# A change to a kernel

A Trainium2 kernel in raw Bass. Each change is traced through the code before it is run; then its result is given, and at the end why.

## The inputs

From the reference program:

~~~python
D_MODEL = 1024
BATCH = 1
SEQ = 1024
DEPTH = 2
CHUNK = 64
N_MIXERS = 2
EPS = 1e-6
RET_HEADS = 4
RET_QK_DIM = D_MODEL // RET_HEADS
RET_V_DIM = 2 * D_MODEL // RET_HEADS
RET_QK_WIDTH = RET_HEADS * RET_QK_DIM
RET_WIDTH = RET_HEADS * RET_V_DIM
ROPE_BASE = 10000.0
ATT_HEADS = 16
ATT_HEAD_DIM = 2 * D_MODEL // ATT_HEADS
ATT_WIDTH = ATT_HEADS * ATT_HEAD_DIM
LEFT_CHUNKS = 8
BAND = (LEFT_CHUNKS + 1) * CHUNK
MAX_REL = 2 * CHUNK
N_RET_LAYERS = (DEPTH + 1) // 2
N_ATT_LAYERS = DEPTH // 2
DEPTH_2 = 1
POOL_WINDOWS = (2, 4, 8, 16)
POOL_WIDTH = D_MODEL // 2
POOL_GROUP = POOL_WIDTH // len(POOL_WINDOWS)
N_HEADS = 8
QK_NOPE = 64
QK_ROPE = 32
QK_HEAD = QK_NOPE + QK_ROPE
V_HEAD = 64
ATTN_WIDTH = N_HEADS * V_HEAD
Q_LORA = D_MODEL // 4
KV_LORA = D_MODEL // 8
MIX_WIDTH = POOL_WIDTH + ATTN_WIDTH
IN_SPLITS = (POOL_WIDTH, POOL_WIDTH, Q_LORA, KV_LORA, QK_ROPE, ATTN_WIDTH)
IN_WIDTH = sum(IN_SPLITS)
ROPE_THETA = 10000.0
Q_BLOCK = 128
def setup_inputs(seed=0):
    out = dict(first_inputs(seed))
    for name, value in second_inputs(seed + 1).items():
        if name != "x":
            out[name + "_2"] = value
    return out
def setup_inputs(seed=0):
    import zlib
    import numpy as np
    out = dict(_drawn_inputs(seed))
    spreads = {}
    factors = {'att_q_g': 8.0,
     'att_k_g': 8.0,
     'att_rel_bias': 2.772,
     'ada_b_2': 6.256,
     'norm_g_2': 6.959,
     'pool_scale_2': 8.0,
     'g_q_lat_2': 8.0,
     'w_uq_2': 5.587,
     'g_kv_lat_2': 8.0,
     'g_qnorm_2': 8.0,
     'g_knorm_2': 8.0}
    for name, (base, spread) in spreads.items():
        noise = np.random.default_rng([zlib.crc32(name.encode()), seed]).standard_normal(out[name].shape)
        drawn = base * np.exp(spread * noise) if base else spread * noise
        out[name] = __import__('jax').numpy.asarray(drawn.astype(out[name].dtype))
    for name, factor in factors.items():
        out[name] = (out[name] * factor).astype(out[name].dtype)
    return out
~~~

## The kernel

This version passes the check below. Parts that the changes do not touch are left out, as marked.

~~~python
from contextlib import ExitStack
import math
import numpy as np
import concourse.bass as bass
from concourse import mybir
F32 = mybir.dt.float32
F32R = mybir.dt.float32r
I32 = mybir.dt.int32
ALU = mybir.AluOpType
ACT = mybir.ActivationFunctionType
AX = mybir.AxisListType
P = 128
D = 1024
S = 1024
NT = S // P
# ... lines 16 to 30 left out
LH, LQK, LNOPE, LROPE, LV = 8, 96, 64, 32, 64
QLAT, KVLAT = 256, 128
LATW = QLAT + KVLAT + LROPE
HR = LROPE // 2
# ... lines 35 to 96 left out
def build_program(nc, t):
    with ExitStack() as ctx:
# ... lines 99 to 122 left out
        def place(name, at, shape, dt=F32):
            size = 4 * int(np.prod(shape[1:]))
            assert at * 1024 + size <= ARENA * 1024, (name, at, size)
            with ExitStack() as own:
                if at:
                    own.enter_context(nc.sbuf_tensor(f"below_{name}", [P, int(at * 256)], F32))
                return own.enter_context(nc.sbuf_tensor(name, shape, dt))
# ... lines 130 to 143 left out
        ang = place("ang", 186, [P, S])
        turns = place("turns", 190, [P, S])
        ada_c = place("ada_c", 164, [P, ADA, 512])
        acc = place("acc", 182, [P, 512])
        m_rowbuf = place("m_rowbuf", 184, [P, 512])
        u_sq = place("u_sq", 196, [P, 1024])
        gate = place("gate", 196, [P, D])
        o_tmp = place("o_tmp", 200, [P, 2, 512])
        cos = place("cos", 196, [P, S])
        sin = place("sin", 200, [P, S])
        r_q = [place(f"r_q{n}", at, [P, 2, S]) for n, at in enumerate((164, 96))]
        r_k = [place(f"r_k{n}", at, [P, 2, S]) for n, at in enumerate((172, 104))]
        r_v = [place(f"r_v{n}", 32 + 16 * n, [P, NT, 512]) for n in range(2)]
        r_g = [place(f"r_g{a}", 64 * a, [P, RH, 4, 512]) for a in range(2)]
        r_olo = [place(f"r_olo{a}", 64 * a, [P, RH, 4, 512], F32R) for a in range(2)]
        r_ohi = [place(f"r_ohi{a}", (32, 96)[a], [P, RH, 4, 512], F32R) for a in range(2)]
        r_s = place("r_s", 112, [P, 2, S])
        r_tmp = place("r_tmp", 180, [P, 2, S])
        r_decay = [place(f"r_decay{n}", at, [P, NT * P]) for n, at in enumerate((188, 120))]
        r_junk = place("r_junk", 124, [P, 512])
        a_at = (164, 96, 108, 52)
        a_q = [place(f"a_q{n}", at, [P, NT, P]) for n, at in enumerate(a_at)]
        a_k = [place(f"a_k{n}", at + 4, [P, NT, P]) for n, at in enumerate(a_at)]
        a_v = [place(f"a_v{n}", at + 8, [P, NT, P]) for n, at in enumerate(a_at)]
        a_g = [place(f"a_g{a}", 64 * a, [P, AH, 512]) for a in range(2)]
        a_olo = [place(f"a_olo{a}", 64 * a, [P, AH, 512], F32R) for a in range(2)]
        a_ohi = [place(f"a_ohi{a}", (32, 96)[a], [P, AH, 512], F32R) for a in range(2)]
        a_p = place("a_p", 176, [P, 3, BANDW])
        a_pT = place("a_pT", 184, [P, 2, BANDW])
        a_bias = place("a_bias", 189, [P, 2, BANDW])
        l_lat = place("l_lat", 164, [P, NT, LATW])
        l_u = place("l_u", 177, [P, 4, PADW])
        l_sum = place("l_sum", 193.25, [P, 2, PADW])
        l_pw = place("l_pw", 201.5, [P, 4, P])
        l_edge = place("l_edge", 203.5, [P, 4, 2, 8])
        l_e8 = place("l_e8", 203.75, [P, 2, 8])
        cos2 = place("cos2", 0, [P, NT, HR])
        sin2 = place("sin2", 0.5, [P, NT, HR])
        l_fr = place("l_fr", 1, [P, 3, NT, HR])
        l_qlhi = place("l_qlhi", 96, [P, 2, S], F32R)
        l_qllo = place("l_qllo", 104, [P, 2, S], F32R)
        l_klhi = place("l_klhi", 4, [P, S], F32R)
        l_kllo = place("l_kllo", 8, [P, S], F32R)
# ... lines 187 to 193 stand in the diff
        l_o = [place(f"l_o{a}", 64 + 16 * a, [P, KD, 512]) for a in range(2)]
        l_olo = [place(f"l_olo{a}", 64 + 16 * a, [P, KD, 512], F32R) for a in range(2)]
        l_ohi = [place(f"l_ohi{a}", 96 + 16 * a, [P, KD, 512], F32R) for a in range(2)]
        l_t = [[[place(f"l_t{n}{k}{low}", 96 + 16 * n + 8 * k + 4 * low, [P, NT, P], F32R) for low in range(2)]
                for k in range(2)] for n in range(2)]
        l_p = place("l_p", 48, [P, 3, S])
        l_pT = [[[place(f"l_pT{low}{n}{c}", at, [P, 4, 2 * P], F32R) for c, at in enumerate(row)]
                 for n, row in enumerate(rows)] for low, rows in enumerate((((144, 148), (152, 156)), ((160, 60), (196, 200))))]
        l_half = place("l_half", 136 + 2 * ((OUT[2, 0] + 3) % RING), [P, 512])
        raw_mix = [place(f"raw_mix{j}", 4 * j, [P, 1024]) for j in range(4)]
        sb("arena", [P, ARENA * 256])
        ld = [sem(f"raw_in{j}") for j in range(5)]
        w_rounded, w_split, w_used = sem("w_rounded"), sem("w_split"), sem("w_used")
        sums_done = sem("sums_done")
        m1s_done = sem("m1s_done")
        ev = sem("ev")
        p_silu, p_unit = sem("p_silu"), sem("p_unit")
        u_sums, u_roots = sem("u_sums"), sem("u_roots")
        chain = sem("chain")
        stored = {c: sem(f"stored_{c}") for c in QUADS}
        const_in, pos_in, late_in = sem("const_in"), sem("pos_in"), sem("late_in")
        c_ready, dve_init = sem("c_ready"), sem("dve_init")
        ada_in = [[sem(f"ada_in{n}{c}") for c in range(3)] for n in range(4)]
        first_acc = sem("first_acc")
        cols_done, cols_ready = sem("cols_done"), sem("cols_ready")
        cols_in = sem("cols_in")
        rope_reduced, rope_tables = sem("rope_reduced"), sem("rope_tables")
        m_in, m_acc, m_red, m_row, m_st = (
            sem(n) for n in ("m_in", "m_acc", "m_red", "m_row", "m_st"))
        x_got = [sem(f"x_got{n}") for n in range(4)]
        x1_got = [sem(f"x1_got{n}") for n in range(4)]
        n_sq, n_root, n_rr, n_xn = (sem(n) for n in ("n_sq", "n_root", "n_rr", "n_xn"))
        n_turned, n_act, n_dve = sem("n_turned"), sem("n_act"), sem("n_dve")
        x_sums, x_round, x_split = sem("x_sums"), sem("x_round"), sem("x_split")
        o_round, o_split = sem("o_round"), sem("o_split")
        o_done, o_free, o_x = sem("o_done"), sem("o_free"), sem("o_x")
        gate_in = sem("gate_in")
        x_saved = [sem(f"x_saved{n}") for n in range(4)]
        rqk_in = [sem(f"rqk_in{n}") for n in range(2)]
        rv_in = [sem(f"rv_in{n}") for n in range(2)]
        rg_in = [sem(f"rg_in{n}") for n in range(RH)]
        rd_in = [sem(f"rd_in{n}") for n in range(2)]
        r_rope, r_sdone, r_sready, r_odone, r_sq, r_root, r_rinv, r_gated, r_turned, r_evac = (
# ... lines 237 to 245 left out
        (l_pads, l_sums, l_roots, l_latok, l_diff, l_ydone, l_yready, l_lturned, l_lhi, l_llo, l_rcopied,
         l_updone, l_upfree, l_sq, l_rr, l_qdone, l_kdone, l_kchain, l_sdone, l_max, l_neg, l_exp, l_rinv, l_prob,
         l_vhi, l_vfree, l_phi, l_half_ok, l_headhi, l_pdone, l_pevac, l_odone, l_gated) = (
            sem(n) for n in ("l_pads", "l_sums", "l_roots", "l_latok", "l_diff", "l_ydone", "l_yready",
                             "l_lturned", "l_lhi", "l_llo", "l_rcopied", "l_updone", "l_upfree", "l_sq", "l_rr",
                             "l_qdone", "l_kdone", "l_kchain", "l_sdone", "l_max", "l_neg", "l_exp", "l_rinv",
# ... lines 252 to 300 left out
                if ring is w_lo:
                    return up_lo[kind[1] // 2][:, kind[1] % 2]
                return (w_hi if kind[1] < 4 else w_lo)[:, n % RING]
            if kind[0] == "P":
                nw = BLOCKS[kind[1]][3]
                return ring[:, n % RING].rearrange("p (k n) -> p k n", k=2)[:, :, 0:nw]
            return ring[:, n % RING]
        def out_rows(l, pair):
            half = PAIRS[l] // 2
            c, k = divmod(2 * pair, half)
            c %= 2
            if l == 0:
                return 32 * (k // 4) + 24 + 4 * c + k % 4
            if l == 1:
                return ATT0 + 40 * (k // 4) + 32 + 4 * c + k % 4
            return MIX0 + 40 + 8 * c + k
        def o_tiles(tensors, l, a, k, b):
            if l == 0:
                return tensors[a][:, k // 4, b, (k % 4) * P:(k % 4 + 1) * P]
            return tensors[a][:, k, b * P:(b + 1) * P]
        def o_pair(tensors, l, a, kp):
            if l == 0:
                return tensors[a][:, kp // 2, :, (kp % 2) * 256:(kp % 2) * 256 + 256]
            return tensors[a][:, 2 * kp:2 * kp + 2, :]
        o_raw = {0: r_g, 1: a_g, 2: l_o}
        o_hi = {0: r_ohi, 1: a_ohi, 2: l_ohi}
        o_lo = {0: r_olo, 1: a_olo, 2: l_olo}
        O_SPLITS = {0: 0, 1: 16, 2: 32}
        def o_split_count(l, a, kp):
            return O_SPLITS[l] + a * (PAIRS[l] // 4) + kp + 1
        def head_unit(heads, h, k):
            return k if h == 0 else (NT + 2) * (h - 1) + 2 + TURN_AT[heads][k] + k + 1
        def prob_unit(heads, e):
            h, i = divmod(e, NT)
            return (NT + 2) * h + 2 + i + (sum(i > at for at in TURN_AT[heads]) if h + 1 < heads else 0)
        def a_unit(h, k):
            return head_unit(AH, h, k)
        def a_prob_unit(e):
            return prob_unit(AH, e)
        l_tables_ = l_tables[:, :].rearrange("p (s e c m n) -> p s e c m n", s=2, e=2, c=2, m=NT)
        l_square = [l_squares[:, n, 0:LH * LQK] for n in range(2)]
        qk_stats = st[:, 0:2 * NT * LH].rearrange("p (s m h) -> p s m h", s=2, m=NT)
        DVE_SCALED = 4
# ... lines 344 to 355 stand in the diff
            return 2 * ((n + 3) % 4)
        def l_head_bank(n):
            bank = 6 if n == 1 else 4
            return psf[0:LQK, bank * 512:bank * 512 + S].rearrange("p (m n) -> p m n", m=NT)
        def l_rows(h):
            return slice(LV * (h % 2), LV * (h % 2) + LV)
        def a_tile(e):
            return e // NT, ORDER[e % NT]
        block = ctx.enter_context(nc.Block())
        @block.sync
        def _(sp):
            def load_raw(j, s):
                k0, nw = (4 if j in (R21, R22) else 0), BLOCKS[s][3]
                c0 = nw if j in (R12, R22) else 0
                w0 = BLOCKS[s][0] + k0
                sp.dma_start(raw_quad(j, s), t["w"][w0:w0 + 4, :, c0:c0 + nw].rearrange("k p n -> p k n"))\
                    .then_inc(ld[j], 16)
            def load_pair(l, p):
                j, _ = raw_pair(l, p)
                w0 = out_rows(l, p)
                sp.dma_start((raw_mix if l == 2 else raw)[j][:, :].rearrange("p (k n) -> p k n", k=2),
                             t["w"][w0:w0 + 2].rearrange("k p n -> p k n")).then_inc(ld[j], 16)
            def load_up(p):
                j, w0 = (R11, R12, R22)[p], MIX0 + 32 + (4, 0, 2)[p]
                sp.dma_start(raw[j][:, :].rearrange("p (k n) -> p k n", k=2),
                             t["w"][w0:w0 + 2].rearrange("k p n -> p k n")).then_inc(ld[j], 16)
            def next_pair(l, p):
                sp.wait_ge(w_split, OUT[l, 0] + 2 * (p - 4) + 2)
                load_pair(l, p)
            def store(s, quad):
                n = SILU.index(s) if s in SILU else UNIT.index(s) if s in UNIT else None
                kind = BLOCKS[s][2]
                if kind == "silu":
                    sp.wait_ge(p_silu, 4 * n + QUADS.index(quad) + 1)
                elif kind == "unit":
                    sp.wait_ge(p_unit, 4 * n + QUADS.index(quad) + 1)
                else:
                    sp.wait_ge(ev, evicted(s, quad))
                a, c = int(quad[1]) - 1, int(quad[2]) - 1
                buf = quad_tile(quads[quad], s)
                if BLOCKS[s][1] == "F":
                    rows, columns = slice(256 * c, 256 * c + 256), slice(512 * a, 512 * a + 512)
                    src = buf
                else:
                    nw = BLOCKS[s][3]
                    rows, columns = slice(512 * a, 512 * a + 512), slice(nw * c, nw * c + nw)
                    src = quads[quad][:, 0:4 * nw].rearrange("p (b n) -> p b n", b=4)
                sp.dma_start(rows_of(s)[rows, columns].rearrange("(b p) n -> p b n", p=P), src)\
# ... lines 404 to 415 left out
            def x_load(l, a, b):
                src = t["x"] if l == 0 else t["res"]
                m = 4 * a + b
                sp.dma_start(x_in[:, b], src[m * P:(m + 1) * P, :]).then_inc(x_got[b], 16)
# ... lines 420 to 622 left out
                sp.wait_ge(a_odone, NT * AH)
                out_loads(1, FIRST_BLOCK[2] if LAST > 1 else None)
            if LAST > 1:
                def l_second():
                    in_memory(LAT)
                    sp.dma_start(l_lat[:, :, :], rows_of(LAT).rearrange("(m p) n -> p m n", p=P)).then_inc(l_latin, 16)
                def l_first():
                    in_memory(LU)
                    sp.wait_ge(n_turned, 48)
                    for n in range(4):
                        sp.dma_start(l_u[:, n, PAD:PAD + S], rows_of(LU)[n * P:(n + 1) * P, :]).then_inc(l_uin[n], 16)
                    sp.dma_start(l_pw[:, :, :], t["pool_w"]).then_inc(l_consts, 16)
                    sp.dma_start(l_edge[:, :, :, :], t["edge"]).then_inc(l_consts, 16)
                    sp.dma_start(st[:, 184:192].bitcast(I32), t["pos2"]).then_inc(l_consts, 16)
                    sp.dma_start(qk_rows[:, 0], t["g_qnorm"][LNOPE:].partition_broadcast(P)).then_inc(l_consts, 16)
                    sp.dma_start(qk_rows[:, 1], t["g_knorm"][LNOPE:].partition_broadcast(P)).then_inc(l_consts, 16)
                def l_after(i):
                    sp.wait_ge(w_used, product_end(31, i))
                    if i == 0:
                        sp.dma_start(cos2[:, :, :], t["inv2"].partition_broadcast(P)).then_inc(l_consts, 16)
                    if i == 5:
                        in_memory(LGP)
                        for a in range(2):
                            sp.dma_start(l_o[a][:, 0:4], rows_of(LGP)[:, 512 * a:512 * a + 512].rearrange(
                                "(g p) n -> p g n", p=P)).then_inc(l_gpin, 16)
                    if i == 6:
                        in_memory(LGA)
                        for a in range(2):
                            sp.dma_start(l_o[a][:, 4:8], rows_of(LGA)[:, 512 * a:512 * a + 512].rearrange(
                                "(g p) n -> p g n", p=P)).then_inc(l_gain, 16)
                projections(2, {29: l_first, 30: l_second}, l_after)
                sp.wait_ge(l_pdone, 2 * head_unit(LH, LH - 1, 0) + 2)
                for n in range(4):
                    load_pair(2, n)
                sp.wait_ge(l_odone, NT * LH // 2)
                gate_load(2)
                out_loads(2, None)
            sp.wait_ge(m_st, 16 * (14 if LAST else 9))
            for b in range(4):
                sp.wait_ge(x_saved[b], 16 * 2 * (LAST + 1))
        @block.gpsimd
        def _(pool):
            def low(n):
# ... lines 666 to 693 stand in the diff
                        pool.tensor_tensor(l_p[:, e % 3], l_p[:, e % 3],
                                           st[:, 136 + e % 4:137 + e % 4].to_broadcast([P, S]), ALU.mult)\
                            .then_inc(l_prob, 1)
                        if 57 <= e < 60:
                            low(n + e - 57)
                    pool.wait_ge(l_gated, 2 * LH)
                if LAST < 2 or not OUT[2, 0] <= n < OUT[2, 0] + 3:
                    low(n)
        @block.tensor
        def _(pe):
            def product(out, a_hi_, a_lo_, b_hi_, b_lo_, first, last):
                pe.matmul(out, a_hi_, b_hi_, start=first, stop=False, skip_group_check=True)
                pe.matmul(out, a_hi_, b_lo_, start=False, stop=False, skip_group_check=True)
                return pe.matmul(out, a_lo_, b_hi_, start=False, stop=last, skip_group_check=True)
            def turn_half(l, a, tiles):
                pe.wait_ge(n_xn, 8 * l + 4 * a + 4)
                for k in tiles:
                    if k >= 4:
                        turned_evac(pe, l, a, k - 4)
                    for b in range(4):
                        tr = pe.transpose(ps[:, 4 + k % 4, b * P:(b + 1) * P], xn[:, b, k * P:(k + 1) * P],
                                          ident[:, :])
                    tr.then_inc(n_turned, 1)
            def bank_wait(s, i):
                if i < 4 and s > 0:
                    pe.wait_ge(ev, evicted(s - 1, ("c21", "u2", "c12", "v")[i]))
                if i < 2 and s in FIRST_BLOCK[1:3]:
                    pe.wait_ge(o_free, 16 * FIRST_BLOCK.index(s) - 4)
                if i == 1 and s - 1 in ADA_BLOCKS:
                    pe.wait_ge(m_row, ADA_BLOCKS.index(s - 1) + 1)
                if i == 4:
                    pe.wait_ge(m1s_done, s + 1)
                if i > 4:
                    pe.wait_ge(ev, evicted(s, "c11" if i == 5 else "u3"))
            def block_product(l, s, i):
                v = VARIANTS[i]
                kind, nw = BLOCKS[s][1], BLOCKS[s][3]
                out = product_banks(s, i)
                bank_wait(s, i)
                for j in range(2):
                    n = PRODUCT[s, i] + j
                    pe.wait_ge(w_split, n + 1)
                    if s == FIRST_BLOCK[l]:
# ... lines 737 to 937 left out
            if LAST > 1:
                projections(2)
                pe.wait_ge(ev, evicted(31, "c21"))
                pe.wait_ge(l_latok, 2)
                for n in range(3):
                    if n == 2:
                        pe.wait_ge(ev, evicted(31, "c12"))
                    for m in range(NT):
                        c = (n + 2) % 3
                        tr = pe.transpose(psf[:, n * 1024 + m * P:][:, 0:P], l_lat[:, m, c * P:(c + 1) * P],
                                          ident[:, :])
                    tr.then_inc(l_lturned, 1)
                for n in range(4):
                    if n == 0:
                        pe.wait_ge(l_diff, 4)
                        pe.wait_ge(l_consts, 16 * 6)
                    else:
                        pe.wait_ge(l_llo, n)
                    for a in range(2):
                        pe.matmul(ps[:, y_bank(n) + a], l_pw[:, n], l_u[:, n, PAD + 512 * a:PAD + 512 * a + 512],
                                  start=True, stop=True).then_inc(l_ydone, 1)
                for u in range(2 * NT):
                    if u < 4:
                        pe.wait_ge(l_llo, max(1, u))
                        pe.wait_ge(l_yready, 2 * u + 2)
                    elif u < NT + 4:
                        pe.wait_ge(l_vfree, u - 3)
                    else:
                        pe.wait_ge(l_upfree, u - 3 - NT)
                    if u in (0, NT):
                        pe.wait_ge(w_split, UP[1 if u == 0 else 5] + 1)
                    bank, tok = up_bank(u), slice((u % NT) * P, (u % NT + 1) * P)
                    for c in range(2):
                        if u < NT:
                            n = UP[c]
                            mm = product(ps[:, bank + c], l_klhi[:, tok], l_kllo[:, tok], w_ring(w_hi, n),
                                         w_ring(w_lo, n), True, True)
                        else:
                            for k in range(2):
                                n = UP[2 + 2 * c + k]
                                mm = product(ps[:, bank + c, 0:384], l_qlhi[:, k, tok], l_qllo[:, k, tok],
                                             w_ring(w_hi, n)[:, 0:384], w_ring(w_lo, n)[:, 0:384], k == 0, k == 1)
                    if u == 2 * NT - 1:
                        mm.then_inc(w_used, 6)
# ... lines 982 to 988 stand in the diff
                    if n > 1:
                        pe.wait_ge(l_pevac, 2 * n)
                    for m in range(NT):
                        tr = pe.transpose(l_head_bank(n)[:, m], (l_k if k else l_q)[:, m, h * LQK:(h + 1) * LQK],
                                          ident[:, :])
                    tr.then_inc(l_pdone, 2)
                def l_scores(e):
                    h, i = divmod(e, NT)
                    if i == 0:
                        pe.wait_ge(l_pevac, 2 * head_unit(LH, h, 1) + 2)
                    if e >= 2:
                        pe.wait_ge(l_exp, e - 1)
                    (q_hi, q_lo), (k_hi, k_lo) = l_t[h % 2]
                    for c in range(2):
                        keys = slice(4 * c, 4 * c + 4)
                        mm = product(ps[:, 2 * (e % 2) + c].rearrange("p (m n) -> p m n", m=4), q_hi[0:LQK, i],
                                     q_lo[0:LQK, i], k_hi[0:LQK, keys], k_lo[0:LQK, keys], True, True)
                    mm.then_inc(l_sdone, 1)
                def l_turn(e):
                    pe.wait_ge(l_prob, e + 1)
                    for c in range(2):
                        pe.wait_ge(l_pevac, 2 * prob_unit(LH, e) + c - 1)
                        for n in range(4 * c, 4 * c + 4):
                            tr = pe.transpose(psf[:, 4 * 512 + n * P:][:, 0:P], l_p[:, e % 3, n * P:(n + 1) * P],
                                              ident[:, :])
                        tr.then_inc(l_pdone, 1)
                def l_values(pair):
                    h, i = divmod(2 * pair, NT)
                    pe.wait_ge(l_pevac, 2 * prob_unit(LH, 2 * pair + 1) + 2)
                    if h and i % 4 == 0:
                        pe.wait_ge(l_gated, 2 * h - 1 + i // 4)
                    out = ps[:, 6 + i // 4, (i % 4) * P:(i % 4 + 2) * P]
                    for n in range(NT):
                        for low in range(2):
                            mm = pe.matmul(out, l_v[:, n, h].rearrange("p e n -> p (e n)"), l_pT[low][pair % 2][n // 4][:, n % 4],
                                           start=(n == 0 and low == 0), stop=(n == NT - 1 and low == 1),
                                           skip_group_check=True)
                    mm.then_inc(l_odone, 1)
                l_turn_head(0, 0)
                l_turn_head(0, 1)
                l_scores(0)
                l_scores(1)
                for e in range(LH * NT):
# ... lines 1032 to 1052 left out
        def _(act):
# ... lines 1054 to 1075 left out
            def stats(l, a, b):
                e = 8 * l + 4 * a + b
                src = x_first if l == 0 and a else x_in
# ... lines 1079 to 1084 left out
                act.activation(xn[:, b], src[:, b], ACT.Square, accum_out=n_st[:, 0, l, 4 * a + b:4 * a + b + 1])\
# ... lines 1086 to 1284 left out
            if LAST > 1:
# ... lines 1286 to 1305 left out
                for u in range(2 * NT):
# ... lines 1307 to 1314 left out
                    if u < NT:
                        kv = ps[:, bank:bank + 2].rearrange("p c n -> p (c n)").rearrange("p (h n) -> p h n", h=LH)
                        act.activation(l_k[:, m].rearrange("p (h n) -> p h n", h=LH)[:, :, 0:LNOPE],
                                       kv[:, :, 0:LNOPE], ACT.Copy)
                        own = l_v[:, m].rearrange("p (g e) f n -> p g e f n", e=2)
                        src = kv[:, :, LNOPE:].rearrange("p (g e) n -> p g e n", e=2)
                        act.activation(own[:, :, 0, 0], src[:, :, 0], ACT.Copy)
                        act.activation(own[:, :, 1, 1], src[:, :, 1], ACT.Copy).then_inc(l_vhi, 1)
                    else:
                        act.activation(l_q[:, m].rearrange("p (c n) -> p c n", c=2), ps[:, bank:bank + 2, 0:384],
                                       ACT.Copy).then_inc(l_upfree, 1)
# ... lines 1326 to 1330 left out
                    else:
                        act.wait_ge(l_upfree, u - NT + 1)
                    if u >= 2:
                        act.wait_ge(l_sums, 2 + u - 1)
                    act.activation(l_square[u % 2], (l_k if u < NT else l_q)[:, m], ACT.Square).then_inc(l_sq, 1)
# ... lines 1336 to 1388 left out
        def _(dve):
# ... lines 1390 to 1394 left out
            def normalized(l, a, b):
                e = 8 * l + 4 * a + b
                r = n_st[:, 1, l, 4 * a + b:4 * a + b + 1]
                src = x_first if l == 0 and a else x_in
# ... lines 1399 to 1401 left out
                dve.tensor_scalar(xn[:, b], src[:, b], r, None, ALU.mult).then_inc(n_xn, 1)
            def turned(l, a, k):
                dve.wait_ge(n_turned, 8 * half_of(l, a) + k + 1)
                dst = x_raw[("a11", "a12", "a21", "a22")[2 * a + k // 4]]
                dve.tensor_scalar(dst[:, k % 4], ps[:, 4 + k % 4], cols[:, l, 1, k:k + 1], cols[:, l, 0, k:k + 1],
                                  ALU.mult, ALU.add).then_inc(n_dve, 1)
# ... lines 1408 to 1412 left out
            def operand_sum(l, v):
                left, op, right = {"s1": ("a21", ALU.add, "a22"), "s2": ("s1", ALU.subtract, "a11"),
# ... lines 1415 to 1439 left out
            def evict(s, what):
# ... lines 1441 to 1450 left out
                dve.tensor_tensor(quad_tile(buf, s), quad_tile(base, s), product_banks(s, i), ALU.add)\
                    .then_inc(ev, 1)
            def unit_sums(s, quad):
# ... lines 1454 to 1456 left out
                dve.tensor_reduce(u_st[:, 0, q], u_sq[:, :].rearrange("p (m n) -> p m n", m=8), AX.X, ALU.add)\
                    .then_inc(u_sums, 1)
            def unit_scale(s, quad):
# ... lines 1460 to 1463 left out
                dve.tensor_tensor(whole, whole, u_st[:, 1, q].unsqueeze(2).to_broadcast([P, 8, P]), ALU.mult)\
                    .then_inc(p_unit, 1)
            def modulation(n, third):
                which = (0, 0, 1, 1, 1, 1, 1, 1, 2, 2, 2, 2, 2, 2)[n]
                c = ccol[:, 3 if which == 2 else 0]
# ... lines 1469 to 1472 left out
                for k in ((0, 1, 2), (3, 4, 5), (6, 7))[third]:
                    other = ada_c[:, KD] if k == 0 else acc[:, :]
                    ins = dve.scalar_tensor_tensor(acc[:, :], ada_c[:, k], c[:, k:k + 1], other, ALU.mult, ALU.add)
# ... lines 1476 to 1553 left out
            def output_tile(l, q, b):
# ... lines 1555 to 1569 left out
                dve.tensor_tensor(x_in[:, b, cut], x_in[:, b, cut], o_tmp[:, n % 2], ALU.add).then_inc(o_x, 1)
# ... lines 1571 to 1574 left out
            def outputs(l):
                half = PAIRS[l] // 4
                if l < LAST:
                    dve.wait_ge(cols_in, 32 * (l + 1))
                    dve.wait_ge(late_in, 48)
                    dve.scalar_tensor_tensor(cols[:, l + 1, 1], cols[:, l + 1, 1], 1.0, norm_col[:, l + 1], ALU.add,
# ... lines 1581 to 1611 left out
            for n, piece in enumerate((0, 2, 3)):
                total = acc_first[:, piece]
                for k in range(ADA):
                    if k % 3 == 0:
                        dve.wait_ge(ada_in[piece][k // 3], 16)
                    src = ada_first[piece][:, k]
                    if k == 0:
                        link(dve.tensor_scalar(total, src, ccol[:, 0, 0:1], None, ALU.mult))
                    elif k < KD:
                        link(dve.scalar_tensor_tensor(total, src, ccol[:, 0, k:k + 1], total, ALU.mult, ALU.add))
                    else:
                        dve.tensor_tensor(total, total, src, ALU.add).then_inc(first_acc, 1)
# ... lines 1624 to 1627 left out
            dve.scalar_tensor_tensor(cols[:, 0, 1], ps[:, 0, KD:2 * KD], 1.0, norm_col[:, 0], ALU.add, ALU.mult)\
# ... lines 1629 to 1638 left out
            def r_rope_step(h, n):
                src = (r_q if n < 3 else r_k)[h % 2]
                first, second = src[:, 0], src[:, 1]
# ... lines 1642 to 1652 left out
                else:
                    dve.tensor_tensor(first, first, r_tmp[:, 1], ALU.subtract)
                    dve.tensor_tensor(second, second, r_tmp[:, 0], ALU.add).then_inc(r_rope, 1)
            def r_angles(step):
# ... lines 1657 to 1665 left out
                if n == 0:
                    link(dve.tensor_scalar(turns[:, :], ang[:, :], 1.0 / TWO_PI, quarter, ALU.mult, ALU.add))
                elif n == 1:
                    link(dve.tensor_scalar(turns[:, :], turns[:, :], MAGIC, MAGIC, ALU.add, ALU.subtract))
                elif n == 2:
                    link(dve.scalar_tensor_tensor(table[:, :], turns[:, :], -C1, ang[:, :], ALU.mult, ALU.add))
                elif n < 5:
                    link(dve.scalar_tensor_tensor(table[:, :], turns[:, :], -C2 if n == 3 else -C3, table[:, :],
                                                  ALU.mult, ALU.add))
                elif n == 5:
                    link(dve.tensor_scalar(table[:, :], table[:, :], quarter * TWO_PI, math.pi, ALU.add, ALU.min))
# ... lines 1677 to 1705 left out
            def r_back(e):
                h, i = divmod(e, NT)
                dve.wait_ge(r_turned, e + 1)
                dve.tensor_tensor(r_g[i // 4][:, h, i % 4].rearrange("p (c n) -> p c n", c=4),
                                  ps[:, 6 + e % 2].rearrange("p (c n) -> p c n", c=4),
                                  gn_col[:, 4 * h:4 * h + 4].unsqueeze(2).to_broadcast([P, 4, P]), ALU.mult)\
# ... lines 1712 to 1729 left out
            if LAST > 0:
# ... lines 1731 to 1736 left out
                def a_maxima(e):
# ... lines 1738 to 1745 left out
                    dve.tensor_tensor_reduce(a_p[:, e % 3, 0:w], psf[:, (e % 2) * 1024:(e % 2) * 1024 + w],
                                             a_bias[:, h % 2, BANDW - w:], 1.0, -3.0e38, ALU.add, ALU.max,
# ... lines 1748 to 1774 left out
            if LAST > 1:
# ... lines 1776 to 1778 left out
                def l_early(s, point):
# ... lines 1780 to 1785 left out
                    if (s, point) in ((30, 3), (31, 0)):
# ... lines 1787 to 1792 left out
                        dve.tensor_reduce(st[:, 8 * n:8 * n + 8], sq, AX.X, ALU.add).then_inc(l_sums, 1)
                        dve.wait_ge(l_sums, n + 1)
                    if (s, point) == (31, 2):
                        dve.wait_ge(l_roots, 1)
                        link(dve.reciprocal(st[:, 16:32], st[:, 16:32]))
                        for n, (lo, width) in enumerate(lat_parts):
                            part = l_lat[:, :, lo:lo + width]
                            r = st[:, 16 + 8 * n:24 + 8 * n].unsqueeze(2).to_broadcast([P, NT, width])
                            dve.tensor_tensor(part, part, r, ALU.mult).then_inc(l_latok, 1)
                def windows(n, before):
# ... lines 1803 to 1806 left out
                    link(dve.tensor_tensor(l_sum[:, 0, 1:PADW], l_u[:, n, 1:PADW], l_u[:, n, 0:PADW - 1],
                                           ALU.add))
                    cur, reach, lo, high = 0, 1, 1, PADW
                    while 2 * reach < window:
                        lo, high = lo + reach, high - reach
                        link(dve.tensor_tensor(l_sum[:, 1 - cur, lo:high], l_sum[:, cur, lo - reach:high - reach],
                                               l_sum[:, cur, lo + reach:high + reach], ALU.add))
# ... lines 1814 to 1836 left out
                                                 l_o[a][:, n], ALU.mult, ALU.mult).then_inc(l_yready, 1)
                lat_low(0)
                dve.wait_ge(l_consts, 16 * 6)
                fr, angle, turn = l_fr[:, 0], l_fr[:, 1], l_fr[:, 2]
                link(dve.tensor_copy(fr[:, :, 0], st[:, 184:192].bitcast(I32)))
                link(dve.tensor_tensor(angle, cos2[:, :, :], fr[:, :, 0:1].to_broadcast([P, NT, HR]), ALU.mult))
                for table, quarter in ((sin2, 0.0), (cos2, 0.25)):
                    link(dve.tensor_scalar(turn, angle, 1.0 / TWO_PI, quarter, ALU.mult, ALU.add))
                    link(dve.tensor_scalar(turn, turn, MAGIC, MAGIC, ALU.add, ALU.subtract))
                    link(dve.scalar_tensor_tensor(table[:, :, :], turn, -C1, angle, ALU.mult, ALU.add))
                    link(dve.scalar_tensor_tensor(table[:, :, :], turn, -C2, table[:, :, :], ALU.mult, ALU.add))
                    link(dve.scalar_tensor_tensor(table[:, :, :], turn, -C3, table[:, :, :], ALU.mult, ALU.add))
                    link(dve.tensor_scalar(table[:, :, :], table[:, :, :], quarter * TWO_PI, math.pi, ALU.add,
                                           ALU.min))
                    dve.tensor_scalar(table[:, :, :], table[:, :, :], -math.pi, None, ALU.max).then_inc(rope_reduced, 1)
                lat_low(1)
                lat_low(2)
                dve.wait_ge(w_split, PRODUCT[31, 6] + 2)
                dve.tensor_copy(l_k[:, :, :].rearrange("p m (h n) -> p m h n", h=LH)[:, :, :, LNOPE:],
                                l_lat[:, :, QLAT + KVLAT:].unsqueeze(2).to_broadcast([P, NT, LH, LROPE]))\
                    .then_inc(l_rcopied, 1)
                dve.wait_ge(l_rcopied, 1)
                gated_pool(0)
                gated_pool(1)
                dve.wait_ge(rope_tables, 4)
                for n in range(2):
                    for e in range(2):
                        row = qk_rows[:, n, e * HR:(e + 1) * HR].unsqueeze(1).to_broadcast([P, NT, HR])
                        for c, table in enumerate((cos2, sin2)):
                            dve.tensor_tensor(l_tables_[:, n, e, c], table[:, :, :], row, ALU.mult)
                link(dve.tensor_scalar(gains[:, 10:11], gains[:, 10:11], LQK ** -0.5, None, ALU.mult))
                gated_pool(2)
                gated_pool(3)
                def qk_sums(u):
                    dve.wait_ge(l_sq, u + 1)
                    dve.tensor_reduce(qk_stats[:, u // NT ^ 1, u % NT], l_square[u % 2].rearrange(
                        "p (h n) -> p h n", h=LH), AX.X, ALU.add).then_inc(l_sums, 1)
                    dve.wait_ge(l_sums, 2 + u + 1)
                def one_over(u):
                    dve.wait_ge(l_roots, u + 2)
                    r = qk_stats[:, u // NT ^ 1, u % NT]
                    if u < DVE_SCALED:
                        link(dve.reciprocal(r, r))
# ... lines 1880 to 1888 stand in the diff
                    dve.tensor_tensor(x1, x1, cos1, ALU.mult)
# ... lines 1890 to 1896 stand in the diff
                        dve.wait_ge(l_ydone, 8)
                    kv = ps[:, up_bank(u):up_bank(u) + 2].rearrange("p c n -> p (c n)").rearrange("p (h n) -> p h n", h=LH)
                    own = l_v[:, u].rearrange("p (g e) f n -> p g e f n", e=2)
                    src = kv[:, :, LNOPE:].rearrange("p (g e) n -> p g e n", e=2)
                    dve.tensor_tensor(own[:, :, 0, 1], src[:, :, 0], own[:, :, 0, 0].bitcast(F32), ALU.subtract)
                    dve.tensor_tensor(own[:, :, 1, 0], src[:, :, 1], own[:, :, 1, 1].bitcast(F32), ALU.subtract)\
                        .then_inc(l_vfree, 1)
# ... lines 1904 to 1915 stand in the diff
                    dve.wait_ge(l_sdone, e + 1)
                    dve.tensor_reduce(st[:, 128 + e % 4:129 + e % 4], psf[:, (e % 2) * 1024:(e % 2) * 1024 + S],
                                      AX.X, ALU.max).then_inc(l_max, 1)
                    dve.wait_ge(l_max, e + 1)
                    dve.tensor_scalar(st[:, 132 + e % 4:133 + e % 4], st[:, 128 + e % 4:129 + e % 4],
                                      qk_stats[:, 0, i, h:h + 1], -1.0, ALU.mult, ALU.mult).then_inc(l_neg, 1)
                def l_inverse(e):
                    dve.wait_ge(l_exp, e + 1)
                    r = st[:, 136 + e % 4:137 + e % 4]
                    dve.reciprocal(r, r).then_inc(l_rinv, 1)
                def l_prob_low(e):
                    for c in range(2):
                        dve.wait_ge(l_phi, 2 * e + c + 1)
                        high, low = (l_pT[n][e // 2 % 2][c][:, :, e % 2 * P:e % 2 * P + P] for n in range(2))
                        dve.tensor_tensor(low, ps[:, 4 + c].rearrange("p (m n) -> p m n", m=4), high.bitcast(F32),
                                          ALU.subtract).then_inc(l_pevac, 1)
                def l_gate(h, a):
                    if h == 0 and a == 0:
                        dve.wait_ge(l_gain, 32)
                    dve.wait_ge(l_odone, 4 * h + 2 * a + 2)
                    tile = l_o[a][l_rows(h), 4 + h // 2]
                    dve.wait_ge(l_half_ok, 2 * h + a + 1)
                    high = l_half[l_rows(h), :]
                    link(dve.tensor_tensor(high, ps[l_rows(h), 6 + a], high, ALU.add))
                    dve.tensor_tensor(tile, high, tile, ALU.mult).then_inc(l_gated, 1)
                def l_head_low(h, k):
                    dve.wait_ge(l_headhi, 2 * h + k + 1)
                    dve.scalar_tensor_tensor(l_t[h % 2][k][1][0:LQK], l_head_bank(head_unit(LH, h, k)),
                                             gains[0:LQK, 10 + k:11 + k], l_t[h % 2][k][0][0:LQK].bitcast(F32),
                                             ALU.mult, ALU.subtract).then_inc(l_pevac, 2)
                l_head_low(0, 0)
                l_head_low(0, 1)
                for e in range(2):
                    l_maxima(e)
                    l_inverse(e)
                for e in range(LH * NT):
                    h, i = divmod(e, NT)
                    turned_head = h + 1 < LH and i - 1 in TURN_AT[LH]
                    if e + 2 < LH * NT:
                        l_maxima(e + 2)
                    if turned_head:
                        l_head_low(h + 1, TURN_AT[LH].index(i - 1))
                        l_inverse(e + 2)
# ... lines 1959 to 1972 left out
def lay_out(inputs):
# ... lines 1974 to 2016 left out
    nope = [np.concatenate([f[n][0, :LNOPE], np.ones(P - LNOPE, np.float32)])[:, None]
# ... lines 2018 to 2043 left out
def kernel(**inputs):
# ... lines 2045 to 2051 left out
    t["res"] = nc.dram_tensor("res", (S, D), F32, kind="Internal").ap()
# ... lines 2053 to 2058 left out
~~~

## The check

Each version is built for the chip and then run in the instruction-level simulator with its race detector on. The run must end, and the outputs must be finite and agree with the reference within bounds. A version can fail by a data race, a semaphore race, a deadlock, NaN or inf, wrong values, a read of memory that it has not written, or a refusal by the build. The simulator fills memory that was never written with NaN and refuses most reads of bytes that still belong to an earlier tile. The race detector takes semaphore waits and drains, with what follows from them, as order. Queue order serves between TensorE's matmuls and transposes, except in the row-tile case below; on another engine it does not order a compute instruction's write after an earlier compute instruction's read, whatever the distance. It also counts as data races, when nothing orders them, two engines on one PSUM bank and 32-partition quadrant, reads included; two matmuls from different row tiles of one tiling mode into one bank and quadrant; and two Pool instructions in which different Q7 cores both read or both write the same 16 partitions, the cores being counted from each operand's start partition. A wait on an engine's compute instruction covers its earlier compute instructions. Most reads of SBUF or PSUM bytes last written under another tensor's name are refused, padding included.

## Change 1, to the kernel above

~~~diff
--- before.py
+++ after.py
@@ -187,7 +187,7 @@
         l_squares = place("l_squares", 120, [P, 2, S])
         l_tables = place("l_tables", 160, [P, S])
         up_lo = [place(f"up_lo{n}", 144 + 4 * j, [P, 2, 512], F32R) for n, j in enumerate((R11, R12, R22))]
-        l_scratch = place("l_scratch", 196, [P, 4, LH, HR])
+        l_scratch = place("l_scratch", 196, [P, 4, 4, LH, HR])
         l_q = place("l_q", 0, [P, NT, LH * LQK])
         l_k = place("l_k", 24, [P, NT, LH * LQK])
         l_v = place("l_v", 164, [P, NT, LH, 2, LV], F32R)
@@ -344,12 +344,12 @@
         def scale_keys(engine, m):
             x = l_k[:, m].rearrange("p (h n) -> p h n", h=LH)
             return engine.tensor_tensor(x, x, qk_stats[:, 1, m].unsqueeze(2).to_broadcast([P, LH, LQK]), ALU.mult)
-        def rope_parts(src, m):
-            x = src[:, m].rearrange("p (h n) -> p h n", h=LH)
-            return x[:, :, LNOPE:LNOPE + HR], x[:, :, LNOPE + HR:]
-        def rope_tables_of(which, m):
-            return [[l_tables_[:, which, e, c, m].unsqueeze(1).to_broadcast([P, LH, HR]) for c in range(2)]
-                    for e in range(2)]
+        def rope_parts(src, g):
+            x = src[:, 4 * g:4 * g + 4].rearrange("p m (h n) -> p m h n", h=LH)
+            return x[:, :, :, LNOPE:LNOPE + HR], x[:, :, :, LNOPE + HR:]
+        def rope_tables_of(which, g):
+            return [[l_tables_[:, which, e, c, 4 * g:4 * g + 4].unsqueeze(2).to_broadcast([P, 4, LH, HR])
+                     for c in range(2)] for e in range(2)]
         def up_bank(u):
             return 2 * ((u + 3) % 4)
         def y_bank(n):
@@ -666,28 +666,29 @@
                 pool.wait_ge(w_rounded, n + 1)
                 pool.tensor_tensor(w_ring(w_lo, n), w_source(n), w_ring(w_hi, n).bitcast(F32), ALU.subtract)\
                     .then_inc(w_split, 1)
-            def key_rope(m):
+            def key_rope(g):
                 def chained(ins, n):
                     ins.then_inc(l_kchain, 1)
-                    pool.wait_ge(l_kchain, 4 * m + n)
-                pool.wait_ge(l_rr, m + 1)
-                if m >= DVE_SCALED:
-                    chained(scale_keys(pool, m), 1)
-                else:
-                    pool.sem_inc(l_kchain, 1)
-                x1, x2 = rope_parts(l_k, m)
-                (cos1, sin1), (cos2_, sin2_) = rope_tables_of(1, m)
+                    pool.wait_ge(l_kchain, 7 * g + n)
+                for m in range(4 * g, 4 * g + 4):
+                    pool.wait_ge(l_rr, m + 1)
+                    if m >= DVE_SCALED:
+                        chained(scale_keys(pool, m), m - 4 * g + 1)
+                    else:
+                        pool.sem_inc(l_kchain, 1)
+                x1, x2 = rope_parts(l_k, g)
+                (cos1, sin1), (cos2_, sin2_) = rope_tables_of(1, g)
                 pool.tensor_tensor(l_scratch[:, 0], x1, sin1, ALU.mult)
-                chained(pool.tensor_tensor(l_scratch[:, 1], x2, sin2_, ALU.mult), 2)
+                chained(pool.tensor_tensor(l_scratch[:, 1], x2, sin2_, ALU.mult), 5)
                 pool.tensor_tensor(x1, x1, cos1, ALU.mult)
-                chained(pool.tensor_tensor(x2, x2, cos2_, ALU.mult), 3)
+                chained(pool.tensor_tensor(x2, x2, cos2_, ALU.mult), 6)
                 pool.tensor_tensor(x1, x1, l_scratch[:, 1], ALU.subtract)
-                chained(pool.tensor_tensor(x2, x2, l_scratch[:, 0], ALU.add), 4)
+                chained(pool.tensor_tensor(x2, x2, l_scratch[:, 0], ALU.add), 7)
             end = len(WSLOTS) if LAST == 2 else PRODUCT[FIRST_BLOCK[LAST + 1], 0]
             for n in range(end):
                 if LAST == 2 and n == OUT[2, 0]:
-                    for m in range(NT):
-                        key_rope(m)
+                    for g in range(2):
+                        key_rope(g)
                     pool.sem_inc(l_kdone, 1)
                     for e in range(LH * NT):
                         pool.wait_ge(l_rinv, e + 1)
@@ -982,7 +983,7 @@
                     else:
                         mm.then_inc(l_updone, 1)
                 pe.wait_ge(l_upfree, NT)
-                pe.wait_ge(l_qdone, NT)
+                pe.wait_ge(l_qdone, 2)
                 pe.wait_ge(l_kdone, 1)
                 def l_turn_head(h, k):
                     n = head_unit(LH, h, k)
@@ -1880,9 +1881,10 @@
                         scale_keys(dve, u).then_inc(l_rr, 1)
                     else:
                         dve.reciprocal(r, r).then_inc(l_rr, 1)
-                def q_rope(m):
-                    x1, x2 = rope_parts(l_q, m)
-                    (cos1, sin1), (cos2_, sin2_) = rope_tables_of(0, m)
+                def q_rope(g):
+                    dve.wait_ge(l_sq, NT + 4 * g + 4)
+                    x1, x2 = rope_parts(l_q, g)
+                    (cos1, sin1), (cos2_, sin2_) = rope_tables_of(0, g)
                     t1, t2 = l_scratch[:, 2], l_scratch[:, 3]
                     dve.tensor_tensor(t1, x1, sin1, ALU.mult)
                     link(dve.tensor_tensor(t2, x2, sin2_, ALU.mult))
@@ -1890,7 +1892,7 @@
                     link(dve.tensor_tensor(x2, x2, cos2_, ALU.mult))
                     dve.tensor_tensor(x1, x1, t2, ALU.subtract)
                     dve.tensor_tensor(x2, x2, t1, ALU.add).then_inc(l_qdone, 1)
-                    dve.wait_ge(l_qdone, m + 1)
+                    dve.wait_ge(l_qdone, g + 1)
                 def value_low(u):
                     dve.wait_ge(l_vhi, u + 1)
                     if u == 0:
@@ -1904,12 +1906,14 @@
                 for u in range(2 * NT + 1):
                     if u < NT:
                         value_low(u)
+                    if u == 2 * NT - 1:
+                        q_rope(1)
                     if u < 2 * NT:
                         qk_sums(u)
                     if u:
                         one_over(u - 1)
-                    if u > NT:
-                        q_rope(u - 1 - NT)
+                    if u == NT + 4:
+                        q_rope(0)
                 dve.wait_ge(l_rr, 2 * NT)
                 def l_maxima(e):
                     h, i = divmod(e, NT)
~~~

### Trace

1. The hunks, in order.
   - `l_scratch` grows from [P,4,8,16] to [P,4,4,8,16] at 196 KiB.
   - `rope_parts` and `rope_tables_of` now take a group g of four token tiles and give [P,4,8,16] views of `l_k`/`l_q` and `l_tables`.
   - `key_rope(g)` on Pool: `l_kchain` counts 7 per group, with four scale steps and then three chained steps. It is called for g in 0, 1.
   - PE waits `l_qdone` 2 in place of NT.
   - `q_rope(g)` on DVE gains `wait_ge(l_sq, NT + 4 * g + 4)`, and its closing wait becomes g + 1.
   - The DVE loop calls `q_rope(1)` at u = 15 before `qk_sums(15)`, and `q_rope(0)` at u = 12 after `one_over(11)`.

2. Space. One plane is 4·8·16·4 = 2048 bytes, so the four planes span 196 to 204 KiB. `l_pT` at 200 with [P,4,256] also ends at 204 in the passing code, so the assert in `place` holds. Pool uses planes 0 and 1 (196 to 200), DVE planes 2 and 3 (200 to 204). The two engines do not meet.

3. Which data did 198 to 204 hold? `l_u` at 177 holds four rows of PADW; the next tensor at 193.25 implies 16.25 KiB, PADW = 1040. `l_sum` then spans 193.25 to 201.375. `l_pw` is 201.5 to 203.5, `l_edge` 203.5 to 203.75, and `l_e8` follows. The growth therefore covers live-looking tensors, and each needs an order.

4. Pool over `l_sum`: can plane 0 or 1 be written while DVE still works on windows? Pool first waits `l_rr` 1 to 4. DVE increments `l_rr` in `one_over`, after all `windows` work, because `gated_pool` and the main loop come later on that queue. A wait on an engine's compute instruction covers its earlier compute instructions. Ordered.

5. DVE over `l_pw`: PE reads `l_pw[:, n]` in eight matmuls, each with `.then_inc(l_ydone, 1)`. `value_low` has `dve.wait_ge(l_ydone, 8)`, right after `if u == 0:`. That precedes `q_rope(0)` at u = 12, so every read has ended before planes 2 and 3 are written. These matmuls themselves wait `l_diff` 4, so the windows that produce their input are over.

6. DVE over its own earlier `l_sum`, `l_edge`, `l_e8`: queue order would not serve for a write after a read. DVE, however, waits on its own later instructions, for example `dve.wait_ge(l_sums, 2 + u + 1)` and every `link`, whose body is left out but whose name and use show a chained increment and wait. The explicit `l_sums` wait alone covers all prior DVE instructions. The load into `l_edge` is covered by the printed `l_consts` wait of 96. No printed line reads `l_sum`, `l_pw` or `l_edge` afterwards.

7. `l_pT[1][1]` at 196 and 200 is written later by `l_prob_low`. That waits `l_phi`, which follows PE transposes behind `l_prob`, issued by Pool after `key_rope(1)` has waited its last count. DVE's own scratch reads end before `dve.wait_ge(l_qdone, 2)`. No overlap in time.

8. `l_kchain` by hand. g = 0: m = 0..3 are below `DVE_SCALED = 4`, giving four `sem_inc`, value 4; then 5, 6, 7. g = 1: m = 4..7 scale on Pool, with waits 7+1, 7+2, 7+3, 7+4 = 8 to 11; then 12, 13, 14. Each target equals the number of increments issued so far, and only Pool increments, so no wait can be met early. The four `sem_inc` carry no data: those keys were scaled by DVE under `scale_keys(dve, u).then_inc(l_rr, 1)`, and `l_rr` 4 was waited.

9. Pool hazards across cores. The Trainium skill's GPSIMD page says consecutive Pool instructions are no barrier between cores. Here every operand starts at partition 0 and each core stays in its own 16 partitions; dependent pairs also have a wait between them. Plane 0's write in g = 1 follows the wait for 7, which covers its read in g = 0. `l_kdone` comes after the wait for 14.

10. Shapes. `src[:, 4g:4g+4]` is [P,4,768] and splits into [P,4,8,96]; columns 64:80 and 80:96 give [P,4,8,16]. The tables give [P,4,16], unsqueezed at 2 and broadcast to [P,4,8,16], so table row m meets tile m. Each operand has three free dims; the Trainium skill's page on scalar operands describes the tensor-tensor layout as three 3-D patterns, and its SBUF page shows a start address with step/count pairs, with partitions counted separately. Read with partitions apart, three free dims fit. All operands are SBUF, so Pool can access them.

11. Does rope spoil the sums of squares of q? Squares must be taken first, since the tables carry gains. `q_rope(0)` touches m = 0..3, squared at u = 8..11; `l_sq` 12 covers u = 11, and `qk_sums(12)` has already waited 13. `q_rope(1)` waits 16, the square of u = 15. ACT's writes into `l_q` precede these squares on ACT. Sound.

12. Can that wait for 16 deadlock? DVE stops at u = 15 before `qk_sums(15)`. ACT's last square waits `l_sums` 2 + 15 - 1 = 16, reached by `qk_sums(13)`; `qk_sums(14)` has even given 17. A root for u = 14 would need 17, also present. PE's product for u = 15 waits `l_upfree` 4, an ACT count. The printed lines show no need for `one_over(14)` or `l_qdone` there. The ACT lines around the root are left out.

13. Inside `q_rope`: t1 and t2 are written, the link waits, x1 and x2 are scaled, the link waits, then subtract and add. `l_qdone` becomes 1 and then 2, each waited before the next group reuses planes 2 and 3. Every q tile is roped once. PE's wait for 2 equals the total; the last add covers all earlier DVE work.

14. Keys: `l_rr` reaches 16 over the loop; key tiles need 4 and 8, reached without help from Pool. `value_low` touches `l_v` and PSUM only, so holding `q_rope` back blocks nobody there.

15. Weighing: the riskiest new access is DVE's write of planes 2 and 3 over `l_pw`, closed by `dve.wait_ge(l_ydone, 8)`. The early `q_rope(1)` is closed by the `l_sq` count of 16. No printed line yields a fault, so the forecast is a pass, with a little doubt for the left-out ACT lines.

Verdict before the run: it passes the check (chance of passing: 87 in 100).

### Result

The version passed the check. It also gave the right result on a Trainium2 chip.

## Why change 1 passed

A near version failed with a data race:

~~~text
RaceCondition: Single-core race (core 0)
WRITE(l_q) without proper synchronization with prior op READ(l_q) which is Activation instruction #1274, but this WRITE is only synchronized with Activation instructions through #1273.
Prior Instruction I-23033 : ACT Activation wait:S[l_sums]>=16 out=[dt.float32@l_squares_set+1024:[[2048, 128], [1, 768]]] in=[dt.float32@l_q_set+5376:[[6144, 128], [1, 768]], 0, 1, 0] func=ActivationFunctionType.Square  update:S[l_sq]++1
[cut]
~~~

From that version to this one:

~~~diff
--- before.py
+++ after.py
@@ -1883,5 +1883,5 @@
                         dve.reciprocal(r, r).then_inc(l_rr, 1)
                 def q_rope(g):
-                    dve.wait_ge(l_upfree, 4 * g + 4)
+                    dve.wait_ge(l_sq, NT + 4 * g + 4)
                     x1, x2 = rope_parts(l_q, g)
                     (cos1, sin1), (cos2_, sin2_) = rope_tables_of(0, g)
~~~

The easiest place to break is the early `q_rope(1)`. The loop calls it at u = 15, before `qk_sums(15)`, and it rewrites the rope columns of `l_q` tiles 4 to 7. ACT must first have read tile 7 with `act.activation(l_square[u % 2], ..., ACT.Square)`, or the norm would be taken over roped values.

The line that holds it is `dve.wait_ge(l_sq, NT + 4 * g + 4)`: for g = 1 it waits 16, and the sixteenth increment sits on that Square. By the code, `qk_sums(14)` gives only 15.

The near version waited `l_upfree` 8, which the last Copy into `l_q` increments, before ACT's Square. Its message names the pair. The read is Square at `l_q_set+5376`, 5376 / 768 = tile 7, Activation #1274. The write was ordered only through #1273, likely that Copy.

The rule comes from the message: a write needs an order after the other engine's read, and a wait on a compute instruction's increment covers that instruction and its engine's earlier compute instructions, not later ones. In the earlier kernel each `q_rope` came after a `qk_sums` that had waited for the same tile's Square.

The wait does not deadlock: that Square needs `l_sums` 16, as the message prints, and `qk_sums(13)` brings it there. For g = 0, `qk_sums(12)` already waited `l_sq` 13, so 12 adds nothing.

The trace in hindsight. Step 11 decided it: "`q_rope(1)` waits 16, the square of u = 15". Step 12 recounted the release correctly: `l_sums` is 16 after `qk_sums(13)`, the value in the near version's message.



Step 15 ranked the `l_pw` overwrite above the tile 7 Square, where the near version broke. Step 12 left the ACT lines around the root open, and step 6 leaned on the left-out body of `link`; the pass settles that neither brings a hang or a reported race in the simulator. The chip run gave the right result.

To carry over. When an in-place update is batched over tiles and moved ahead of the step that consumed the last tile's statistics, check that its wait counts the last reader of that tile, not the instruction that filled it, and that this reader can finish without the moved work.
